# A change to a kernel

A Trainium2 kernel in raw Bass. Each change is traced through the code before it is run; then its result is given, and at the end why.

## The inputs

From the reference program:

~~~python
D_MODEL = 2048
BATCH = 1
SEQ = 256
DEPTH = 1
PLE_DIM = 256
MIX_WIDTH = D_MODEL
LRU_WIDTH = MIX_WIDTH // 2
LRU_BLOCKS = 16
LRU_BLOCK_DIM = LRU_WIDTH // LRU_BLOCKS
CONV_WIDTH = 4
LRU_C = 8.0
HEAD_DIM = 64
N_HEADS = (MIX_WIDTH - LRU_WIDTH) // HEAD_DIM
N_KV = 4
HEADS_PER_KV = N_HEADS // N_KV
KV_W = N_KV * HEAD_DIM
CMP_LEN = 32
CMP_STRIDE = 16
CMP_HIDDEN = 256
SEL_BLOCK = 64
N_SELECT = 16
N_LOCAL_FORCED = 2
WINDOW = 512
Q_BLOCK = 128
SEL_Q_CHUNK = 32
N_BUCKETS = 32
MAX_DISTANCE = 128
D_FF = 4 * D_MODEL
NORM_EPS = 1e-6
NEG_INF = -1e30
FORCE_SCORE = 1e4
IN_SIZES = (LRU_WIDTH, LRU_WIDTH, N_HEADS * HEAD_DIM, KV_W, KV_W, KV_W, KV_W, KV_W, KV_W, 3 * N_HEADS)
IN_DIM = sum(IN_SIZES)
SPLIT_POINTS = tuple(int(v) for v in np.cumsum(IN_SIZES)[:-1])
DEPTH_2 = 2
CTX_LEN = 256
GRID_W = 64
D_MIX = D_MODEL
ATT_WIDTH = D_MIX // 2
POOL_WIDTH = D_MIX // 4
CONV_WIDTH_2 = D_MIX - ATT_WIDTH - POOL_WIDTH
ATT_HEADS = 8
ATT_HD = ATT_WIDTH // (2 * ATT_HEADS)
def setup_inputs(seed=0):
    out = dict(first_inputs(seed))
    for name, value in second_inputs(seed + 1).items():
        if name != "x":
            out[name + "_2"] = value
    return out
def setup_inputs(seed=0):
    import zlib
    import numpy as np
    out = dict(_drawn_inputs(seed))
    spreads = {}
    factors = {'lru_ba': 8.0,
     'lru_bx': 8.0,
     'cmp_pe_k': 5.624,
     'b_mod_2': 5.995,
     'norm_g_2': 6.825,
     'lambda_q1_2': 8.0,
     'lambda_k1_2': 7.837,
     'lambda_q2_2': 64.0,
     'lambda_k2_2': 64.0,
     'subln_g_2': 22.844,
     'pool_scale_2': 8.0,
     'b_dw_2': 55.855,
     'conv_ln_g_2': 39.476,
     'conv_ln_b_2': 64.0}
    for name, (base, spread) in spreads.items():
        noise = np.random.default_rng([zlib.crc32(name.encode()), seed]).standard_normal(out[name].shape)
        drawn = base * np.exp(spread * noise) if base else spread * noise
        out[name] = jnp.asarray(drawn.astype(out[name].dtype))
    for name, factor in factors.items():
        out[name] = (out[name] * factor).astype(out[name].dtype)
    return out
~~~

## The kernel

This version passes the check below. Parts that the changes do not touch are left out, as marked.

~~~python
from contextlib import ExitStack
import numpy as np
import concourse.bass as bass
from concourse import mybir
F32 = mybir.dt.float32
F32R = mybir.dt.float32r
ALU = mybir.AluOpType
ACT = mybir.ActivationFunctionType
AX = mybir.AxisListType
P = 128
SEQ = 256
TB = SEQ // P
D = 2048
KT = D // P
CH = 512
UK = 4
UPC = KT // UK
# ... lines 18 to 20 left out
GATES = 48
# ... lines 22 to 29 left out
MODCH = 3 * D // CH
MODSS = 2 * D // CH
# ... lines 32 to 37 left out
MODB = [(0, MODSS + i) for i in range(MODCH - MODSS)] + [(1, i) for i in range(MODCH)]
VEC_TILES = 5
C_MIXPRE, C_MLPPRE, C_GLRU, C_GNSA, C_NG2, C_CONVW, C_CONVB, C_LAM = 0, 16, 32, 40, 48, 80, 112, 120
C_BA, C_BX, C_PSCALE, C_BDW, C_LNG, C_LNB, C_C, C_CCTX = 128, 136, 144, 152, 160, 168, 176, 192
C_BMOD, C_PEK, C_PEV = 256, 352, 368
C_DW = 384
# ... lines 44 to 49 stand in the diff
    n = 255 - np.arange(CH)
    pos = np.maximum(n, 0)
    large = 16 + (np.log(np.maximum(pos, 1).astype(np.float32) / np.float32(16)) / np.float32(np.log(8.0))
                  * np.float32(16)).astype(np.int32)
# ... lines 54 to 61 left out
    for half, p in enumerate((t // 64, t % 64)):
        ang = p.astype(np.float32)[:, None] * inv[None, :]
        cos[:, 32 * half:32 * half + 32] = np.concatenate([np.cos(ang)] * 2, 1)
        sin[:, 32 * half:32 * half + 32] = np.concatenate([-np.sin(ang), np.sin(ang)], 1)
    rcount = np.zeros((4, SEQ), np.float32)
    for g, w in enumerate((2, 4, 8, 16)):
# ... lines 68 to 73 left out
def build(nc, I, out):
    ctx = ExitStack()
    with ctx:
# ... lines 77 to 91 left out
        ones = sb("ones", [P, P])
# ... lines 93 to 97 left out
        stat = sb("stat", [P, 16])
# ... lines 99 to 111 left out
        with region(0) as st:
            h = sb("h", [P, TB, D], F32, st)
            raw = sb("raw", [P, UPC, UK, CH], F32, st)
            ax_hi = sb("ax_hi", [P, KT, SEQ], F32R, st)
            ax_lo = sb("ax_lo", [P, KT, SEQ], F32R, st)
# ... lines 117 to 138 left out
        with region(AY) as st:
# ... lines 140 to 147 left out
            with ExitStack() as st2_:
# ... lines 149 to 152 left out
                thT = sb("thT", [P, 8, SEQ], F32, st2_)
# ... lines 154 to 170 left out
        zgT = modp_a[0:GATES, 0:SEQ]
# ... lines 172 to 261 left out
        with region(182272) as st:
            modp_b = sb("modp_b", [P, CH], F32, st)[:, :]
# ... lines 264 to 289 left out
        ps = ctx.enter_context(nc.psum_tensor("ps", [P, 8, CH], F32))
# ... lines 291 to 320 left out
        BY = {ph.name: ph for ph in PH}
# ... lines 322 to 340 left out
        for sm in (1, 0):
            PREPS.append(dict(
                name=f"m2_1{sm}", src=(h, xa)[sm], kt=KT, rms=True, mat=eye, xn=xa,
                junk=(zst[:, 0].rearrange("p a b -> p (a b)"), W1.e[:, :, :, :].rearrange("p a b c -> p (a b c)"))[sm],
                hi=(ax_hi, ay_hi)[sm], lo=(ax_lo, ay_lo)[sm], off=0, tmp=tmp,
                scale=lambda k, sm=sm: modc[:, 1, sm, 1, k:k + 1], shift=lambda k, sm=sm: modc[:, 1, sm, 0, k:k + 1], units=0))
        t, nr, nt = 0, 0, 0
        for pr in PREPS:
            pr["t0"], pr["r0"], pr["n0"] = t, nr, nt
            t += pr["kt"] // 2
            nt += pr["kt"] // 2 if pr["tmp"] is not None else 0
# ... lines 352 to 355 left out
        def steps(name):
            return range(PR[name]["kt"] // 2)
        class Unit:
            def __init__(self, ph, i, u, r, s, p, a):
# ... lines 360 to 366 stand in the diff
                ph = BY[name]
                k = done.get(name, 0)
                done[name] = k + 1
                if ph.split and k % UPC == 0:
                    a_ += 2
                out_.append(Unit(ph, k // UPC, k % UPC, r_, s_ if ph.split else None, None if ph.split else p_, a_))
                s_, p_ = s_ + (1 if ph.split else 0), p_ + (0 if ph.split else 1)
            return out_
        order = []
        for n in range(37):
            order += ["in1" if n < 36 else "in1g"] + ["mod0"] * sum(at.count(n) for at in MOD0_AT)
# ... lines 378 to 384 stand in the diff
        HAND = laid(order)
        SPLIT = [x for x in HAND if x.s is not None]
        def of(name):
            return [x for x in HAND if x.ph.name == name]
        IN1, MOD0, CTX0, CMP, PP = of("in1") + of("in1g"), of("mod0"), of("in2_0c"), of("cmp"), of("pp")
        MOD1 = of("mod1")
        OUT1, MLP, GATE, X0 = of("out1"), of("mlp"), of("gate"), of("in2_0x")
# ... lines 392 to 395 left out
        ROWS = [m_ for m_, (l, col) in enumerate(MODB) if col >= MODSS]
        COLS = [m_ for m_, (l, col) in enumerate(MODB) if col < MODSS]
        def before(those, m_):
            return len([i for i in those if i < m_])
        def chunk(xs, i):
            return xs[UPC * i:UPC * i + UPC]
# ... lines 402 to 411 left out
        def half(x, b):
            return x.a + b, (x.a + b) % 3
# ... lines 414 to 426 left out
        raw_in = [sem(f"raw_in{i}") for i in range(UPC)]
        plain_used = sem("plain_used")
        hi_ready, lo_ready = sem("hi_ready"), sem("lo_ready")
        unit_used = sem("unit_used")
        half_done, half_out = sem("half_done"), sem("half_out")
# ... lines 432 to 438 left out
        const_in, ones_set = sem("const_in"), sem("ones_set")
# ... lines 440 to 453 left out
        def wcols(ph, i):
            if isinstance(i, int):
                return slice(ph.col0 + i * CH, ph.col0 + i * CH + ph.width)
            return bass.ds(i * CH + ph.col0, CH)
# ... lines 458 to 470 left out
        def ev(name):
            if name not in one_shot:
                one_shot[name] = sem(name)
            return one_shot[name]
# ... lines 475 to 515 left out
        def _(sp):
            sp.dma_start(eye[:, :], I["k_eye"]).then_inc(ev("x_in0"), 16)
            sp.dma_start(h[:, :, 0:CH], x_rows[:, :, 0:CH]).then_inc(ev("x_in0"), 16)
            for n, x in enumerate(HAND):
# ... lines 520 to 527 stand in the diff
                        sp.dma_start(dst, src).then_inc(const_in, 16)
                if n >= UPC:
                    prev = HAND[n - UPC]
                    if prev.s is not None:
# ... lines 532 to 538 stand in the diff
                elif x.ph.name == "in1g":
                    sp.dma_start(used(raw[:, x.slot], x).rearrange("p (k n) -> p k n", n=GATES), x.ph.w[:, :, wcols(x.ph, 0)])\
                      .then_inc(raw_in[x.slot], 16)
                elif x.ph.kind == "pp":
                    sp.dma_start(raw[:, x.slot, 0:2, :], I["ple_proj"][0].rearrange("(k p) n -> p k n", p=P)[
                        :, :, x.u * CH:x.u * CH + CH]).then_inc(raw_in[x.slot], 16)
                elif x.ph.kind == "modb":
                    l, col = MODB[x.i]
                    sp.dma_start(raw[:, x.slot], w_mod[l][:, UK * x.u:UK * x.u + UK, col * CH:col * CH + CH])\
                      .then_inc(raw_in[x.slot], 16)
                elif x.ph.name == "mlp":
# ... lines 550 to 554 left out
                    sp.dma_start(raw[:, x.slot], src).then_inc(raw_in[x.slot], 16)
                else:
                    sp.dma_start(raw[:, x.slot], x.ph.w[:, UK * x.k:UK * x.k + UK, wcols(x.ph, x.col)])\
                      .then_inc(raw_in[x.slot], 16)
            for n, (b, c_) in enumerate(((0, slice(0, CH)), (0, slice(CH, 3 * CH)), (0, slice(3 * CH, D)), (1, slice(3 * CH, D)))):
                sp.wait_ge(ev("fin_ready"), n + 1)
                sp.dma_start(out[0, b * P:b * P + P, c_], h[:, b, c_]).then_inc(ev("out_done"), 16)
            sp.wait_ge(ev("out_done"), 16 * 5)
        @block.tensor
        def _(pe):
            mm = nc.tensor.matmul
            def prep(name, groups=None):
                for g in groups or steps(name):
                    pr, g, n = group(name, g)
                    if pr["rms"] and g == 0 and "late" not in pr:
                        pe.wait_ge(xn_ready, 2 * pr["r0"] + 2)
                    if n >= 4:
                        pe.wait_ge(a_lo, n - 3)
                    for k in range(2):
                        for b in range(TB):
                            src = pr["xn"][:, b, (2 * g + k) * P:(2 * g + k) * P + P]
                            dst = ps[:, 4 + n % 4, (k * TB + b) * P:(k * TB + b + 1) * P]
                            if pr["mat"] is eye:
                                ins = nc.tensor.transpose(dst, src, eye[:, :])
                            else:
                                ins = mm(dst, src, flip[:, :], start=True, stop=True)
# ... lines 581 to 587 stand in the diff
                    if b == 0:
                        pe.wait_ge(lo_ready, 2 * x.s + kh + 1)
                    if x.u == 0 and a >= 3 and kh == 0:
                        pe.wait_ge(half_out, a - 2)
                    if i == 2 and middle is not None:
                        middle()
                    tt = slice(b * P, b * P + P)
                    dst = ps[:, bank, :]
                    for k in range(2 * kh, 2 * kh + 2):
                        kk, nth = UK * x.k + k, UK * x.u + k
                        mm(dst, hi_[:, kk, tt], whi[:, x.s % 2, k, :], start=(nth == 0), stop=False)
                        mm(dst, hi_[:, kk, tt], wlo[:, x.s % 2, k, :], start=False, stop=False)
                        ins = mm(dst, lo_[:, kk, tt], whi[:, x.s % 2, k, :], start=False, stop=(nth == KT - 1))
                    if x.u == UPC - 1 and (b, kh) == (0, 1):
                        ins.then_inc(half_done, 1)
                    if b == 1:
                        ins.then_inc(unit_used, 1)
            def gates_unit(x, A):
                pe.wait_ge(lo_ready, 2 * x.s + 2)
                pe.wait_ge(half_out, x.a - 1)
# ... lines 608 to 611 left out
                for k in range(KT):
                    c_ = slice(k * w, k * w + w)
# ... lines 614 to 617 left out
                ins.then_inc(unit_used, 2)
            def mod_products(y, bank):
                pe.wait_ge(raw_in[y.slot], y.landed)
                for k in range(UK):
                    ins = mm(ps[32 * k:32 * k + 32, bank, :], cvec[:, UK * y.u + k, :], raw[:, y.slot, k],
                             start=(y.u == 0), stop=(y.u == UPC - 1))
                ins.then_inc(plain_used, 1)
            def mod_columns(modp, bank):
                for j in range(4):
                    ins = mm(ps[:, bank, 2 * j:2 * j + 2], modp[:, j * P:j * P + P], sel[:, :], start=True, stop=True)
                ins.then_inc(ev("modc_sum"), 1)
            AX_, AY_ = (ax_hi, ax_lo), (ay_hi, ay_lo)
# ... lines 630 to 637 stand in the diff
                prep("mix1", range(4, 8))
                yield 1
                pe.wait_ge(const_in, 16 * N_VEC)
                pe.wait_ge(ev("vec_cols"), 1)
# ... lines 642 to 650 left out
            def lru():
                for src, chunks, slot in ((zu, 2, 9), (zg, 4, 17)):
                    yield slot
                    pe.wait_ge(ev("vec_cols"), 4)
                    pe.wait_ge(half_out, 2 * chunks)
# ... lines 656 to 674 left out
                pe.wait_ge(ones_set, 3)
                pe.wait_ge(ev("lru_sig"), 16)
                for j in range(8):
                    if j % 4 == 0:
                        pe.wait_ge(ev("lru_ysq"), j // 4 + 1)
                    ins = mm(ps[:, 4, 0:SEQ], ones[:, :], aT[:, j, :], start=(j == 0), stop=(j == 7))
# ... lines 681 to 683 left out
                prep("m2_01", range(0, 2))
                yield 35
                prep("m2_01", range(2, 4))
                yield 36
                prep("m2_01", range(4, 8))
            early, beside = Beside(vectors()), Beside(lru())
            for n, x in enumerate(IN1):
                if n < UPC:
                    pe.wait_ge(a_lo, PR["mix1"]["t0"] + 2 * (n + 1))
                done = [m_ for m_, at in enumerate(MOD0_AT) if n == at[3] + 1]
# ... lines 694 to 703 stand in the diff
                        if y.p == 0:
                            pe.wait_ge(ev("cvec_ready"), 1)
                        elif y.u == 0:
                            pe.wait_ge(ev("modc_set"), y.i)
                        mod_products(y, 3)
                beside(n)
            def nsa():
                yield 0
                pe.wait_ge(half_out, 20)
                pe.wait_ge(ev("modc_set"), MODSS)
                pe.wait_ge(a_lo, PR["m2_01"]["t0"] + 8)
                for b in range(TB):
                    ins = nc.tensor.transpose(ps[:, 7, b * GATES:b * GATES + GATES], zgT[:, b * P:b * P + P], eye[0:GATES, 0:GATES])
# ... lines 717 to 740 left out
                for x in CMP:
# ... lines 742 to 745 left out
                    pe.wait_ge(raw_in[x.slot], x.landed)
# ... lines 747 to 959 left out
            for n, x in enumerate(MLP):
                q, j = x.i // 8, x.i % 8
                if x.u == 2 and 1 <= j <= 4:
                    turn(x, j - 1)
                if x.i == 0:
                    pe.wait_ge(a_lo, PR["mlp"]["t0"] + 2 * (x.u + 1))
# ... lines 966 to 979 stand in the diff
                    else:
                        mm(ps[0:2, 3, :], sel[:, :], modp_b, start=True, stop=True).then_inc(ev("modc_sum"), 1)
                beside(n)
                if n == 120:
# ... lines 984 to 989 left out
            def heads(l, W, xs):
                at = {n: (l + (n in SHARED)) * k for n, k in TOTAL.items()}
                end = lambda p: chunk(xs, p)[0].a + 2
                for n in range(54):
                    yield n + 1
                    if n - 3 in S_AT:
# ... lines 996 to 999 left out
                        if j % 8 == 0:
                            pe.wait_ge(half_out, end((AT_V0, AT_V1)[j // 8]))
# ... lines 1002 to 1019 left out
            def mixing(l, W, xs):
                at = {n: (l + (n in SHARED)) * k for n, k in TOTAL.items()}
                end = lambda p: chunk(xs, p)[0].a + 2
                for n in range(54):
# ... lines 1024 to 1031 left out
                    if n == 12:
                        pe.wait_ge(half_out, end(AT_U))
# ... lines 1034 to 1050 left out
                    if n in TURNS:
# ... lines 1052 to 1057 left out
                        elif src == "c":
                            pe.wait_ge(half_out, chunk(CTX1, i // 2)[0].a + 2)
# ... lines 1060 to 1089 left out
                    if n in (46, 47):
                        pe.wait_ge(half_out, end((AT_GP, AT_GC)[n - 46]))
# ... lines 1092 to 1124 left out
            def small(i):
                y = PP[i]
                pe.wait_ge(raw_in[y.slot], y.landed)
# ... lines 1128 to 1134 left out
            mix0, mix1 = Beside(mixing(0, W0, X0)), Beside(mixing(1, W1, X1))
            heads0, heads1 = Beside(heads(0, W0, X0)), Beside(heads(1, W1, X1))
            for n, x in enumerate(REST):
# ... lines 1138 to 1147 left out
                if x in O0[0:UPC] + O1[0:UPC]:
                    pe.wait_ge(ev("yT_lo"), 7 * (x in O1) + (7 if x.u == UPC - 1 else 5))
# ... lines 1150 to 1163 left out
        def _(act):
# ... lines 1165 to 1176 left out
            def prep(name, groups=None):
                for g in groups or steps(name):
                    pr, g, n = group(name, g)
                    if pr["units"] and g == 0:
                        act.wait_ge(unit_used, 2 * pr["units"])
                    k = pr["off"] + 2 * g
                    if pr["tmp"] is None:
                        act.wait_ge(t_psum, n + 1)
                        src = ps[:, 4 + n % 4, :].rearrange("p (k t) -> p k t", k=2)
                        if pr["scale"] is None:
                            ins = A(pr["hi"][:, k:k + 2, :], src, ACT.Copy)
                        else:
                            for k_ in range(2):
                                ins = A(pr["hi"][:, k + k_, :], src[:, k_], ACT.Copy, scale=pr["scale"](2 * g + k_))
                        ins.then_inc(a_hi, 1)
                        continue
# ... lines 1193 to 1200 stand in the diff
            def root(n):
                act.wait_ge(ev("rms_sum"), n + 1)
                A(rinv[:, n, :], rinv[:, n, :], ACT.Sqrt, bias=epsc[:, 0:1], scale=1.0 / D).then_inc(ev("rms_root"), 1)
            def mod_part(m_, y, modp, bank):
                act.wait_ge(plain_used, y.p + 1)
                if m_:
                    act.wait_ge(ev("modc_sum"), m_)
                A(modp, ps[:, bank, :], ACT.Copy).then_inc(ev("modp_in"), 1)
            def mod_row(m_):
                k = before(ROWS, m_)
                act.wait_ge(ev("modc_sum"), MODSS + m_ + 1)
                if k >= 2:
                    act.wait_ge(mod_out[k % 2], 16 * (k // 2))
                A(modst_b[:, k % 2, :], ps[0:2, 3, :], ACT.Copy).then_inc(ev("mod_row"), 1)
            act.dma_start(vmix[:, :], rows(I["norm_mix_pre"][0])).then_inc(ev("x_in0"), 16)
# ... lines 1216 to 1221 stand in the diff
            prep("mix1", range(2, 4))
            hand_split(IN1[1])
            prep("mix1", range(4, 8))
            halves = [slice(0, 4), slice(4, 8)]
            def lru():
# ... lines 1227 to 1235 left out
                for hf in range(2):
                    yield 18 + 2 * hf
                    for i, (dst, b0, cb) in enumerate(((rT, 4, C_BA), (igT, 6, C_BX))):
# ... lines 1239 to 1251 left out
                for hf, hs in enumerate(halves):
                    yield 24 + hf
                    act.wait_ge(ev("lru_q"), hf + 1)
                    A(thT[:, hs, :], thT[:, hs, :], ACT.Sqrt).then_inc(ev("lru_sqrt"), 1)
                for hf, hs in enumerate(halves):
                    yield 27 + 2 * hf
                    act.wait_ge(ev("lru_y"), hf + 1)
                    A(aT[:, hs, :], xc[:, hs, :], ACT.Square).then_inc(ev("lru_ysq"), 1)
# ... lines 1260 to 1269 left out
            def early():
# ... lines 1271 to 1273 left out
                act.wait_ge(ones_set, 4)
# ... lines 1275 to 1277 left out
                act.wait_ge(ones_set, 5)
# ... lines 1279 to 1302 left out
            act.wait_ge(half_out, 18)
            def nsa():
                yield 0
                for b in range(TB):
                    for i, src in enumerate((0, 1, 2, 4)):
                        A(kdup[b][:, 4 * i:4 * i + 4, 0, :], k4(b, src), ACT.Copy).then_inc(ev("nsa_dup"), 1)
                yield 1
                act.wait_ge(unit_used, 2 * IN1[-1].s + 2)
                for hs in halves:
                    A(ax_hi[:, hs, :], thT[:, hs, :], ACT.Copy).then_inc(ev("lru_hi"), 1)
                yield 3
                act.wait_ge(ev("nsa_gr"), 2)
                A(gsig[:, :, :], ps[:, 7, 0:TB * GATES].rearrange("p (b n) -> p b n", b=TB), ACT.Sigmoid).then_inc(ev("nsa_gs"), 1)
# ... lines 1316 to 1320 left out
                for n in range(len(BATCH) + 3):
# ... lines 1322 to 1335 left out
                    if 2 <= n < len(BATCH) + 2:
# ... lines 1337 to 1342 left out
                        if att == 0:
                            A(PT[0:NCMP, 0:4, :].rearrange("p a b -> p (a b)"), ps[0:NCMP, 5, :], ACT.Copy).then_inc(ev("S_PT"), 1)
# ... lines 1345 to 1356 left out
            def squares(xs, i, n):
                for b in range(TB):
                    a, bank = half(chunk(xs, i)[0], b)
                    act.wait_ge(unit_used, 2 * chunk(xs, i)[3].s + 2) if b else act.wait_ge(half_done, a // 2 + 1)
# ... lines 1361 to 1378 left out
            def hT_part(c):
                act.wait_ge(hT_psum, c + 1)
                act.wait_ge(unit_used, 2 * MLP[32 * (c // 4)].s)
                A(ay_hi[:, UK * (c % 4):UK * (c % 4) + UK, :].rearrange("p (a b) c -> p a (b c)", b=2), ps[:, 4:6, :],
                  ACT.Copy).then_inc(hT_hi, 1)
            def down_squares(i):
                for b in range(TB):
                    act.wait_ge(half_out, chunk(MLP, 28 + i)[0].a + b + 1)
# ... lines 1387 to 1391 left out
            def context():
# ... lines 1393 to 1395 left out
                for n in range(5, 128):
# ... lines 1397 to 1414 left out
                    if n in C_TURNS:
                        m_ = C_TURNS.index(n)
                        act.wait_ge(ev("e_T"), 3 + m_)
                        A(cqk[:, m_ % 4 // 2, 2 * (m_ % 2):2 * (m_ % 2) + 2, :], pair(6), ACT.Copy).then_inc(ev("e_c"), 1)
# ... lines 1419 to 1427 left out
                    if n - 3 in S_CTX:
# ... lines 1429 to 1432 left out
                        A(caT[:, :], ps[:, 7, 0:SEQ], ACT.Copy).then_inc(ev("d_aTc"), 1)
# ... lines 1434 to 1466 left out
                    if n == 112:
                        act.wait_ge(ev("c_poolo"), 2)
                        A(ax_hi[:, 8:12, :], cgpr[:, :, :], ACT.Copy).then_inc(ev("e_hi"), 1)
                        act.wait_ge(ev("c_y"), 2)
                        A(ax_hi[:, 12:16, :], cgcT[:, :, :], ACT.Copy).then_inc(ev("e_hi"), 1)
                    if n in (113, 117):
                        act.wait_ge(ev("d_yT"), (n - 109) // 4)
                        for i in range(2):
                            hd = n - 113 + 2 * i
                            A(ax_hi[:, hd:hd + 2, :], pair(6 + i), ACT.Copy, scale=csub[:, 0:1]).then_inc(ev("e_hi"), 1)
            beside = Beside(context())
            for n, x in enumerate(MLP):
                if n >= 2:
                    hand_split(x)
# ... lines 1481 to 1490 stand in the diff
                for b in range(TB):
                    a, bank = half(chunk(GATE, i)[0], b)
                    act.wait_ge(unit_used, 2 * chunk(GATE, i)[3].s + 2) if b else act.wait_ge(half_done, a // 2 + 1)
                    if i >= 2:
                        act.wait_ge(gate_mul, 2 * (i - 2) + b + 1)
                    A(zst[:, i % 2, b], ps[:, bank, :], ACT.Sigmoid).then_inc(half_out, 1)
            def mixing(l, W, xs):
                at = {n: (l + (n in SHARED)) * k for n, k in TOTAL.items()}
                for n in range(54):
                    yield n
                    if n == 8:
                        act.wait_ge(half_out, chunk(CTX1, 3)[0].a + 2) if l else act.wait_ge(ev("kv_in"), 32)
                        A(W.vc[:, :, :], vcr[:, :, :], ACT.Copy).then_inc(ev("d_in"), 1)
# ... lines 1504 to 1515 left out
                    if n in TURNS:
# ... lines 1517 to 1523 left out
                        A(dst, pair(7), ACT.Copy).then_inc(ev("d_Tc"), 1)
# ... lines 1525 to 1540 left out
                    if n - 2 in S_AT:
# ... lines 1542 to 1545 left out
                        A(W.aT[:, j % 2, :], ps[:, 5, :], ACT.Copy).then_inc(ev("d_aTc"), 1)
# ... lines 1547 to 1572 left out
                    if n == 48:
                        act.wait_ge(ev("c_poolo"), at["c_poolo"] + 2)
                        A(W.hi[:, 8:12, :], gpr[:, :, :], ACT.Copy).then_inc(ev("y_hi"), 1)
                    if n in (49, 50):
                        i = n - 49
                        act.wait_ge(ev("c_y"), at["c_y"] + i + 1)
                        A(W.hi[:, 12 + 2 * i:14 + 2 * i, :], W.gcT[:, 2 * i:2 * i + 2, :], ACT.Copy).then_inc(ev("y_hi"), 1)
# ... lines 1580 to 1585 left out
            def rows_out(xs, i, dst, f=ACT.Copy):
                for b in range(TB):
                    a, bank = half(chunk(xs, i)[0], b)
                    if i == 0 and b == 0:
                        act.wait_ge(half_out, a)
                    act.wait_ge(unit_used, 2 * chunk(xs, i)[3].s + 2) if b else act.wait_ge(half_done, a // 2 + 1)
                    A(dst[:, b, :], ps[:, bank, :], f).then_inc(half_out, 1)
# ... lines 1593 to 1606 left out
            mix0, mix1 = Beside(mixing(0, W0, X0)), Beside(mixing(1, W1, X1))
# ... lines 1608 to 1656 left out
        def _(dve):
# ... lines 1658 to 1667 left out
            def prep(name, groups=None):
                for g in groups or steps(name):
                    pr, g, n = group(name, g)
                    if pr["tmp"] is None:
                        dve.wait_ge(a_hi, n + 1)
                        k = pr["off"] + 2 * g
                        src = ps[:, 4 + n % 4, :].rearrange("p (k t) -> p k t", k=2)
                        if pr["scale"] is None:
                            ins = V.tensor_tensor(pr["lo"][:, k:k + 2, :], src, f32v(pr["hi"][:, k:k + 2, :]), ALU.subtract)
                        else:
                            for k_ in range(2):
                                ins = V.scalar_tensor_tensor(out=pr["lo"][:, k + k_, :], in0=src[:, k_], scalar=pr["scale"](2 * g + k_),
                                                             in1=f32v(pr["hi"][:, k + k_, :]), op0=ALU.mult, op1=ALU.subtract)
                        ins.then_inc(a_lo, 1)
                        continue
                    dve.wait_ge(t_psum, n + 1)
                    if n >= 4:
                        dve.wait_ge(a_lo, n - 3)
                    for k in range(2):
                        kk = 2 * g + k
                        src = ps[:, 4 + n % 4, k * SEQ:k * SEQ + SEQ]
                        if pr["shift"] is None:
                            ins = V.tensor_scalar(pr["tmp"][:, n % 4, k], src, pr["scale"](kk), None, ALU.mult)
                        else:
                            ins = V.tensor_scalar(pr["tmp"][:, n % 4, k], src, pr["scale"](kk), pr["shift"](kk), ALU.mult, ALU.add)
                    ins.then_inc(t_tmp, 1)
# ... lines 1694 to 1716 left out
            halves = [slice(0, 4), slice(4, 8)]
            def lru():
                yield 5
                dve.wait_ge(a_lo, PR["mix1"]["t0"] + 8)
# ... lines 1721 to 1771 left out
                for hf, hs in enumerate(halves):
# ... lines 1773 to 1779 left out
                    V.tensor_tensor(xc[:, hs, :], rT[:, hs, :], gT[:, hs, :], ALU.mult).then_inc(ev("lru_y"), 1)
# ... lines 1781 to 1794 left out
            def keep(j):
                for b in range(TB):
                    a = 2 * j + b
                    dve.wait_ge(unit_used, 8 * j + 8) if b else dve.wait_ge(half_done, j + 1)
                    V.tensor_scalar(kept(j)[:, b], ps[:, a % 3, :], rinv[:, 5, b:b + 1], None, ALU.mult).then_inc(half_out, 1)
            def early():
                yield 1
                for b in range(TB):
                    dve.wait_ge(rms_ready, b + 1)
                    V.reciprocal(rinv[:, 5, b:b + 1], stat[:, 2 + b:3 + b]).then_inc(xn_ready, 1)
# ... lines 1805 to 1821 left out
            def mod_set(l, m_, count):
                bm = cols[:, C_BMOD + 48 * l:C_BMOD + 48 * l + 2 * KT]
                dve.wait_ge(ev("modc_sum"), count)
                k0 = 4 * (m_ % 4)
                for sm in range(2):
                    col = ps[:, 3, sm:8:2]
                    if m_ < 4:
                        ins = V.tensor_tensor(modc[:, l, sm, 0, k0:k0 + 4], col, bm[:, k0:k0 + 4], ALU.add)
                    else:
                        link(V.scalar_tensor_tensor(out=modc[:, l, sm, 1, k0:k0 + 4], in0=col, scalar=1.0,
                                                    in1=bm[:, KT + k0:KT + k0 + 4], op0=ALU.add, op1=ALU.add))
                        ins = V.tensor_tensor(modc[:, l, sm, 1, k0:k0 + 4], modc[:, l, sm, 1, k0:k0 + 4],
                                              cols[:, C_NG2 + KT * l + k0:C_NG2 + KT * l + k0 + 4], ALU.mult)
                ins.then_inc(ev("modc_set"), 1)
            def mod_columns():
                for m_ in range(MODSS):
                    yield MOD0_AT[m_][3] + 1
                    mod_set(0, m_, m_ + 1)
            steps_ = [Beside(early()), Beside(mod_columns()), Beside(lru())]
# ... lines 1841 to 1851 stand in the diff
                for b in range(TB):
                    ins = V.tensor_scalar(zgt[:, b, :], ps[:, 7, b * GATES:b * GATES + GATES], rinv[:, 5, b:b + 1], None, ALU.mult)
                ins.then_inc(ev("zgt_in"), 1)
                for b in range(TB):
                    for i, src in enumerate((0, 1, 2, 4)):
                        V.tensor_copy(kdup[b][:, 4 * i:4 * i + 4, 1, :], zkv[:, b, src].rearrange("p (g d) -> p g d", d=64))\
                            .then_inc(ev("nsa_dup2"), 1)
                dve.wait_ge(ev("nsa_qT"), 1)
                dve.wait_ge(a_lo, PR["m2_01"]["t0"] + 8)
# ... lines 1861 to 1876 stand in the diff
                            for e in range(2):
                                rows = slice(64 * e, 64 * e + 64)
                                kt_ = kT[rows, 4 * kv:4 * kv + 4, e:SEQ]
                                src = bass.AP(kt_.tensor, kt_.offset, [list(kt_.ap[0]), [2, 16], [SEQ, 4], [16, NCMP]])
# ... lines 1881 to 1936 left out
            def evacuated(xs, i, b):
                x = chunk(xs, i)
                dve.wait_ge(unit_used, 2 * x[3].s + 2) if b else dve.wait_ge(half_done, x[0].a // 2 + 1)
                return ps[:, half(x[0], b)[1], :]
            def to_memory(xs, i):
# ... lines 1942 to 1944 left out
                for b in range(TB):
                    stage_ = zsc[:, zi % 2, b] if xs is CTX0 else zst[:, zi % 2, b]
                    V.tensor_copy(stage_, evacuated(xs, i, b)).then_inc(half_out, 1)
# ... lines 1948 to 1953 left out
            def gained(i):
                if i == 0:
                    dve.wait_ge(ev("gb_in"), 16)
                for b in range(TB):
                    src = evacuated(OUT1, i, b)
                    dve.wait_ge(ev("post_sq"), 2 * i + b + 1)
                    V.tensor_tensor(yb[:, b, i * CH:i * CH + CH], src, gain[0][:, i * CH:i * CH + CH], ALU.mult).then_inc(half_out, 1)
# ... lines 1961 to 1985 left out
            def hT_part(c):
                dve.wait_ge(hT_hi, c + 1)
                V.tensor_tensor(ay_lo[:, UK * (c % 4):UK * (c % 4) + UK, :].rearrange("p (a b) c -> p a (b c)", b=2), ps[:, 4:6, :],
                                f32v(ay_hi[:, UK * (c % 4):UK * (c % 4) + UK, :]).rearrange("p (a b) c -> p a (b c)", b=2),
                                ALU.subtract).then_inc(hT_lo, 1)
            def evac_mlp(i):
                q, j = i // 8, i % 8
                for b in range(TB):
                    src = evacuated(MLP, i, b)
                    if j < 4:
# ... lines 1996 to 1998 left out
                        V.tensor_scalar(zst[:, c % 2, b], src, rinv[:, 1, b:b + 1], 0.0, ALU.mult, ALU.max).then_inc(half_out, 1)
                    else:
                        dst = yb[:, b, (j - 4) * CH:(j - 3) * CH]
                        if q == 0:
                            V.tensor_copy(dst, src).then_inc(half_out, 1)
                        else:
                            V.tensor_tensor(dst, src, dst, ALU.add).then_inc(half_out, 1)
# ... lines 2006 to 2013 left out
            def context():
                for n in range(128):
# ... lines 2016 to 2031 left out
                    if n - 2 in S_CTX:
# ... lines 2033 to 2038 left out
                        V.scalar_tensor_tensor(out=ce[:, 0, :], in0=ce[:, 1, :], scalar=cst[:, s_, 6:7],
                                               in1=ce[:, 0, :], op0=ALU.mult, op1=ALU.subtract).then_inc(ev("d_a"), 1)
# ... lines 2041 to 2046 left out
                    if n == 85:
# ... lines 2048 to 2051 left out
                        V.tensor_tensor(cbv[:, :, :], cbv[:, :, :], cln[:, 0, :].unsqueeze(1).broadcast_to([P, 4, SEQ]),
                                        ALU.subtract).then_inc(ev("e_mu"), 1)
# ... lines 2054 to 2075 left out
                    if n == 113:
                        for i, t_ in enumerate((cgpr, cgcT)):
                            dve.wait_ge(ev("e_hi"), i + 1)
                            V.tensor_tensor(ax_lo[:, 8 + 4 * i:12 + 4 * i, :], t_[:, :, :], f32v(ax_hi[:, 8 + 4 * i:12 + 4 * i, :]),
                                            ALU.subtract).then_inc(ev("e_lo"), 1)
                    if n in (114, 118):
                        for i in range(2):
                            hd = n - 114 + 2 * i
                            dve.wait_ge(ev("e_hi"), 3 + hd // 2)
                            V.scalar_tensor_tensor(out=ax_lo[:, hd:hd + 2, :], in0=ps[:, 6 + i, :].rearrange("p (g t) -> p g t", g=2),
                                                   scalar=csub[:, 0:1], in1=f32v(ax_hi[:, hd:hd + 2, :]),
                                                   op0=ALU.mult, op1=ALU.subtract).then_inc(ev("e_lo"), 1)
            early, beside = Beside(c_maxima()), Beside(context())
            for n, x in enumerate(MLP):
                early(n - 2)
                if n >= 2:
                    if n % 4 == 1:
# ... lines 2093 to 2100 stand in the diff
                if n % 4 == 3 and 1 <= x.i % 8 <= 4:
                    hT_part(x.i // 8 * 4 + x.i % 8 - 1)
            def gated(i):
                for b in range(TB):
                    dve.wait_ge(half_out, chunk(GATE, i)[0].a + b + 1)
                    if b == 0:
                        dve.wait_ge(plain_used, PP[i].p + 1)
                    c_ = slice(i * CH, i * CH + CH)
                    link(V.tensor_tensor(zst[:, i % 2, b], zst[:, i % 2, b], ps[:, 4 + 2 * (i % 2) + b, :], ALU.mult))
                    V.tensor_tensor(h[:, b, c_], h[:, b, c_], zst[:, i % 2, b], ALU.add).then_inc(gate_mul, 1)
            def scaled(i):
                c_ = slice(i * CH, i * CH + CH)
# ... lines 2113 to 2115 left out
            def ctx_residual(i):
# ... lines 2117 to 2120 left out
                dve.wait_ge(half_out, a)
                for b in range(TB):
                    V.tensor_tensor(ft[b], evacuated(F1, i, b), fgate[:, c_], ALU.mult).then_inc(half_out, 1)
                for b in range(TB):
                    dve.wait_ge(half_out, a + b + 1)
# ... lines 2126 to 2136 left out
            def mixing(l, W, xs):
                at = {n: (l + (n in SHARED)) * k for n, k in TOTAL.items()}
                end = lambda p: chunk(xs, p)[0].a + 2
                def gated_heads(i):
                    dve.wait_ge(half_out, end((AT_GA0, AT_GA1)[i]))
# ... lines 2142 to 2147 left out
                def heads_low(i):
                    for m_ in range(2):
                        dve.wait_ge(ev("y_hi"), at["y_hi"] + 4 + 2 * i + m_)
                        hd = 4 * i + 2 * m_
                        V.scalar_tensor_tensor(out=W.lo[:, hd:hd + 2, :],
                                               in0=ps[:, (5, 3)[i] + m_, :].rearrange("p (g t) -> p g t", g=2),
                                               scalar=subcol[:, 0:1], in1=f32v(W.hi[:, hd:hd + 2, :]),
                                               op0=ALU.mult, op1=ALU.subtract).then_inc(ev("yT_lo"), 1)
                for n in range(54):
                    yield n
                    if n - 1 in S_AT:
# ... lines 2159 to 2164 left out
                        V.scalar_tensor_tensor(out=W.e[:, j % 2, 0, :], in0=W.e[:, j % 2, 1, :], scalar=stx[:, s_, 6:7],
                                               in1=W.e[:, j % 2, 0, :], op0=ALU.mult, op1=ALU.subtract).then_inc(ev("d_a"), 1)
# ... lines 2167 to 2187 left out
                    if n == 42:
                        dve.wait_ge(ev("c_s1"), at["c_s1"] + 1)
                        link(V.tensor_scalar(W.ln[:, 0, :], ps[:, 7, 0:SEQ], 1.0 / 512, None, ALU.mult))
                        V.tensor_tensor(bvx[:, :, :], bvx[:, :, :], W.ln[:, 0, :].unsqueeze(1).broadcast_to([P, 4, SEQ]),
                                        ALU.subtract).then_inc(ev("c_mu"), 1)
# ... lines 2193 to 2200 left out
                    if n == 48:
# ... lines 2202 to 2206 left out
                        V.tensor_tensor(W.lo[:, 8:12, :], gpr[:, :, :], f32v(W.hi[:, 8:12, :]), ALU.subtract).then_inc(ev("yT_lo"), 1)
# ... lines 2208 to 2214 left out
                    if n in (49, 50):
                        i = n - 49
                        dve.wait_ge(ev("y_hi"), at["y_hi"] + 2 + i)
                        V.tensor_tensor(W.lo[:, 12 + 2 * i:14 + 2 * i, :], W.gcT[:, 2 * i:2 * i + 2, :],
                                        f32v(W.hi[:, 12 + 2 * i:14 + 2 * i, :]), ALU.subtract).then_inc(ev("yT_lo"), 1)
# ... lines 2220 to 2243 left out
            early1, mix1 = Beside(maxima(1, W1)), Beside(mixing(1, W1, X1))
# ... lines 2245 to 2298 left out
        def _(pool):
# ... lines 2300 to 2302 left out
            def prep(name, groups=None):
                for g in groups or steps(name):
                    pr, g, n = group(name, g)
                    k = pr["off"] + 2 * g
                    pool.wait_ge(a_hi, n + 1)
                    nc.gpsimd.tensor_tensor(pr["lo"][:, k:k + 2, :], pr["tmp"][:, n % 4], f32v(pr["hi"][:, k:k + 2, :]),
                                            ALU.subtract).then_inc(a_lo, 1)
# ... lines 2310 to 2330 left out
            def store_ctx(chunks):
                for i in chunks:
                    zi = i
                    pool.wait_ge(half_out, chunk(CTX0, i)[0].a + 2)
# ... lines 2335 to 2348 left out
            pool.wait_ge(a_lo, PR["mlp"]["t0"] + 8)
# ... lines 2350 to 2361 left out
            def window_sums():
# ... lines 2363 to 2374 left out
                TT(cd[:, :, :], cd[:, :, :], cup[:, :, 8:8 + SEQ], ALU.subtract).then_inc(ev("c_pool"), 1)
# ... lines 2376 to 2409 left out
            def ctx_loads(i):
                cs = slice(2 * CH * i, 2 * CH * i + 2 * CH)
# ... lines 2412 to 2416 left out
            def ctx_store(i):
                pool.wait_ge(ev("f_done"), i + 1)
                c_ = slice((i % 2) * CH, (i % 2) * CH + CH)
                dma(c1_d.rearrange("(b p) n -> p b n", p=P)[:, :, i * CH:i * CH + CH], fctx[:, :, c_]).then_inc(ev("f_out"), 16)
            for i in range(8 * FF_Q):
                if i == 1:
                    pool.wait_ge(ev("e_T"), 1)
# ... lines 2424 to 2430 stand in the diff
                        dma(mod_d[l][:, col * CH:col * CH + CH], modst_b[:, k % 2, :]).then_inc(mod_out[k % 2], 16)
                if i % 8 < 4:
                    c = i // 8 * 4 + i % 8
                    for b in range(TB):
                        pool.wait_ge(half_out, chunk(MLP, i)[0].a + b + 1)
# ... lines 2436 to 2438 left out
            for zp in range(2):
                pool.wait_ge(mod_out[zp], 16 * len(ROWS) // 2)
# ... lines 2441 to 2457 left out
            def mixing(l, W, xs):
# ... lines 2459 to 2461 left out
                pool.wait_ge(unit_used, 2 * (F1, CTX1)[l][-1].s + 2)
# ... lines 2463 to 2465 left out
                pool.wait_ge(half_out, end(AT_B))
# ... lines 2467 to 2479 left out
                TT(W.d[:, :, :], W.d[:, :, :], up[:, :, 8:8 + SEQ], ALU.subtract).then_inc(ev("c_pool"), 1)
# ... lines 2481 to 2486 left out
                for p in (AT_Q0, AT_K0, AT_Q1, AT_K1):
                    x4 = W.rows[p][:, :, :].rearrange("p b (h f) -> p b h f", h=8)
                    x6 = W.rows[p][:, :, :].rearrange("p b (h r a f) -> p b h r a f", h=8, r=2, a=2)
                    pool.wait_ge(half_out, end(p))
# ... lines 2491 to 2548 left out
~~~

## The check

Each version is built for the chip and then run in the instruction-level simulator with its race detector on. The run must end, and the outputs must be finite and agree with the reference within bounds. A version can fail by a data race, a semaphore race, a deadlock, NaN or inf, wrong values, a read of memory that it has not written, or a refusal by the build. The simulator fills memory that was never written with NaN and refuses most reads of bytes that still belong to an earlier tile.

## Change 1, to the kernel above

~~~diff
--- before.py
+++ after.py
@@ -44,6 +44,7 @@
 LAM_INIT = [0.8 - 0.6 * float(np.exp(-0.3 * l)) for l in range(2)]
 BATCH = [(att, g, tb) for g in range(4) for att in range(3) for tb in range(TB)]
 N_VEC, N_CONST = 1 + 18 + 2, 4 + 4
+MOD1_AT = 4
 MOD0_AT = [(3 + 4 * m, 4 + 4 * m, 5 + 4 * m, 5 + 4 * m) for m in range(8)]
 def host_constants():
     eye = np.eye(P, dtype=np.float32)
@@ -360,7 +361,7 @@
                 self.ph, self.i, self.u, self.r, self.s, self.p, self.a = ph, i, u, r, s, p, a
                 self.k = KORD[u] if ph.name in ("out2_0", "out2_1") else u
                 self.col = ORD[i] if ph.name in ("in2_0x", "in2_1x") else i
-                self.slot, self.landed = r % UPC, 16 * (r // UPC + 1)
+                self.slot, self.landed = r % UPC, 16 * (r // UPC + (2 if r % UPC == 1 else 1))
         def laid(order):
             out_, done, s_, p_, a_ = [], {}, 0, 0, -2
             for r_, name in enumerate(order):
@@ -378,7 +379,7 @@
         order += ["in2_0c"] * 5 + ["cmp", "in2_0c", "in2_0c"] * 4 + ["in2_0c"] * 35
         order += ["out1"] * 16 + ["in2_0c"] * 4
         for n in range(128):
-            order += ["mlp"] + (["mod1"] * 2 if n < 7 * len(MODB) and n % 7 in (1, 4) else [])
+            order += ["mlp"] + (["mod1"] * 2 if MOD1_AT <= n < 7 * len(MODB) + MOD1_AT and (n - MOD1_AT) % 7 in (1, 4) else [])
         order += ["out2_0c"] * 8 + ["gate", "gate", "pp", "gate", "gate"] * 4 + ["out2_0c"] * 8
         for l in range(2):
             order += (["in2_1c"] * 16 if l else []) + [f"in2_{l}x"] * 52 + [f"out2_{l}"] * 16
@@ -520,8 +521,10 @@
                 if n == 1:
                     sp.wait_ge(ev("x_in0"), 48)
                     sp.dma_start(h[:, :, CH:2 * CH], x_rows[:, :, CH:2 * CH]).then_inc(ev("x_in1"), 16)
+                    sp.wait_ge(raw_in[1], 16)
+                    sp.wait_ge(raw_in[0], 16)
+                if n == 2:
                     sp.dma_start(h[:, :, 2 * CH:D], x_rows[:, :, 2 * CH:D]).then_inc(ev("x_in2"), 16)
-                    sp.wait_ge(raw_in[0], 16)
                 if n == UPC:
                     sp.wait_ge(ones_set, 2)
                     for dst, src in small[8:]:
@@ -532,7 +535,11 @@
                         sp.wait_ge(lo_ready, 2 * prev.s + 2)
                     else:
                         sp.wait_ge(plain_used, prev.p + 1)
-                if x.ph.kind == "cmp":
+                if n == 0:
+                    for kh in range(2):
+                        ks = slice(2 * kh, 2 * kh + 2)
+                        sp.dma_start(raw[:, 0, ks], x.ph.w[:, ks, wcols(x.ph, x.col)]).then_inc(raw_in[1 - kh], 16)
+                elif x.ph.kind == "cmp":
                     src = I["cmp_w1_k" if x.u < 2 else "cmp_w1_v"][0].rearrange("(k p) n -> p k n", p=P)
                     sp.dma_start(raw[:, x.slot].rearrange("p a b -> p (a b)").rearrange("p (k n) -> p k n", n=256),
                                  src[:, 8 * (x.u % 2):8 * (x.u % 2) + 8, :]).then_inc(raw_in[x.slot], 16)
@@ -581,7 +588,7 @@
                     ins.then_inc(t_psum, 1)
             def hand_unit(x, A, middle=None):
                 hi_, lo_ = A
-                by_rows = x.u in (0, UPC - 1)
+                by_rows = x.u in (0, UPC - 1) and x.s > 0
                 for i in range(2 * TB):
                     b, kh = (i // 2, i % 2) if by_rows else (i % 2, i // 2)
                     a, bank = half(x, b)
@@ -630,8 +637,6 @@
             pe.wait_ge(ev("x_in0"), 48)
             nc.tensor.transpose(ps[:, 3, 0:KT], vmix[:, :], eye[0:KT, 0:KT]).then_inc(ev("vec_T"), 1)
             prep("mix1", range(0, 2))
-            pe.wait_ge(ev("x_in1"), 16)
-            prep("mix1", range(2, 4))
             def vectors():
                 yield 0
                 pe.wait_ge(ev("x_in2"), 16)
@@ -694,10 +699,13 @@
                 def total():
                     pe.wait_ge(ev("modp_in"), done[0] + 1)
                     mod_columns(modp_a, 3)
+                def second():
+                    pe.wait_ge(ev("x_in1"), 16)
+                    prep("mix1", range(2, 4))
                 if x.ph.name == "in1g":
                     gates_unit(x, AX_)
                 else:
-                    hand_unit(x, AX_, total if done else None)
+                    hand_unit(x, AX_, total if done else second if n == 0 else None)
                 early(n)
                 for m_, at in enumerate(MOD0_AT):
                     for y in MOD0[4 * m_ + at.index(n):4 * m_ + at.index(n) + at.count(n)] if n in at else []:
@@ -966,14 +974,14 @@
                 if j == 4:
                     pe.wait_ge(hT_lo, q * 4 + x.u + 1)
                 hand_unit(x, AX_ if j < 4 else AY_)
-                m_, at = n // 7, n % 7
-                if m_ < len(MODB) and at in (1, 4):
+                m_, at = (n - MOD1_AT) // 7, (n - MOD1_AT) % 7
+                if 0 <= m_ < len(MODB) and at in (1, 4):
                     if at == 1 and m_:
                         pe.wait_ge(ev("modc_set"), MODSS + before(COLS, m_))
                         pe.wait_ge(ev("mod_row"), before(ROWS, m_))
                     for u in ((0, 1) if at == 1 else (2, 3)):
                         mod_products(MOD1[4 * m_ + u], 3)
-                elif m_ < len(MODB) and at == 5:
+                elif 0 <= m_ < len(MODB) and at == 5:
                     pe.wait_ge(ev("modp_in"), MODSS + m_ + 1)
                     if m_ in COLS:
                         mod_columns(modp_b, 3)
@@ -1193,8 +1201,11 @@
                     act.wait_ge(t_tmp, n - pr["t0"] + pr["n0"] + 1)
                     A(pr["hi"][:, k:k + 2, :], pr["tmp"][:, n % 4], ACT.Copy).then_inc(a_hi, 1)
             def hand_split(x):
-                act.wait_ge(raw_in[x.slot], x.landed)
                 for kh in range(2):
+                    if x.s == 0:
+                        act.wait_ge(raw_in[1 - kh], 16)
+                    elif kh == 0:
+                        act.wait_ge(raw_in[x.slot], x.landed)
                     if x.s >= 2:
                         act.wait_ge(unit_used, 2 * (x.s - 2) + kh + 1)
                     A(part(whi[:, x.s % 2], x, kh), part(raw[:, x.slot], x, kh), ACT.Copy).then_inc(hi_ready, 1)
@@ -1216,6 +1227,8 @@
             act.wait_ge(ones_set, 2)
             for dst, src in small[0:8]:
                 act.dma_start(dst, src).then_inc(const_in, 16)
+            act.wait_ge(ones_set, 3)
+            A(stat[:, 15:16], ones[:, 0:1], ACT.Copy)
             act.wait_ge(ev("vec_cols"), 1)
             prep("mix1", range(0, 2))
             hand_split(IN1[0])
@@ -1481,10 +1494,11 @@
                 beside(n - 2)
                 if n % 4 == 3 and 1 <= x.i % 8 <= 4:
                     hT_part(x.i // 8 * 4 + x.i % 8 - 1)
-                if n % 7 == 6 and n // 7 < len(MODB):
-                    mod_part(MODSS + n // 7, MOD1[4 * (n // 7) + 3], modp_b, 3)
-                if n % 7 == 1 and n // 7 - 1 in ROWS:
-                    mod_row(n // 7 - 1)
+                m_, at = (n - MOD1_AT) // 7, (n - MOD1_AT) % 7
+                if at == 6 and 0 <= m_ < len(MODB):
+                    mod_part(MODSS + m_, MOD1[4 * m_ + 3], modp_b, 3)
+                if at == 1 and m_ - 1 in ROWS:
+                    mod_row(m_ - 1)
                 if n % 4 == 2 and x.i > 28:
                     down_squares(x.i - 29)
             def sigmoids(i):
@@ -1841,11 +1855,12 @@
             for n, x in enumerate((IN1 + CTX0[0:2])[2:]):
                 if n >= 3 and n % 4 == 3:
                     keep(n // 4)
+                if x is CTX0[1]:
+                    dve.wait_ge(unit_used, 2 * IN1[-1].s + 2)
+                    V.tensor_copy(zgT, ps[0:GATES, half(IN1[-1], 0)[1], 0:SEQ]).then_inc(half_out, TB)
                 hand_low(x)
                 for beside in steps_:
                     beside(n)
-            dve.wait_ge(unit_used, 2 * IN1[-1].s + 2)
-            V.tensor_copy(zgT, ps[0:GATES, half(IN1[-1], 0)[1], 0:SEQ]).then_inc(half_out, TB)
             def nsa():
                 yield 0
                 dve.wait_ge(ev("nsa_gr"), 1)
@@ -1861,16 +1876,14 @@
                 V.tensor_copy(qT[:, :, :].rearrange("p (a b) t -> p a (b t)", b=2), ps[:, 3:7, :]).then_inc(ev("nsa_qc"), 1)
                 for half_ in range(2):
                     yield 1 + half_
-                    if half_ == 1:
-                        for i, hs in enumerate(halves):
-                            dve.wait_ge(ev("lru_hi"), i + 1)
-                            ins = V.tensor_tensor(ax_lo[:, hs, :], thT[:, hs, :], f32v(ax_hi[:, hs, :]), ALU.subtract)
-                        link(ins)
                     dve.wait_ge(ev("nsa_kT"), half_ + 1)
                     if half_ == 0:
                         dve.wait_ge(t_psum, PR["m2_01"]["t0"] + 8)
                     V.tensor_copy(kT[:, 8 * half_:8 * half_ + 8, :].rearrange("p (a b) t -> p a (b t)", b=2),
                                   ps[:, 3:7, :]).then_inc(ev("nsa_kc"), 1)
+                    hs = halves[half_]
+                    dve.wait_ge(ev("lru_hi"), half_ + 1)
+                    link(V.tensor_tensor(ax_lo[:, hs, :], thT[:, hs, :], f32v(ax_hi[:, hs, :]), ALU.subtract))
                     if half_ == 0:
                         dve.wait_ge(ev("nsa_kc"), 1)
                         for kv in range(2):
@@ -2093,8 +2106,9 @@
                         evac_mlp(n // 4 - 1)
                     hand_low(x)
                 beside(n - 2)
-                if n % 7 == 1 and n // 7 - 1 in COLS:
-                    mod_set(1, MODB[n // 7 - 1][1], MODSS + n // 7)
+                m_, at = (n - MOD1_AT) // 7, (n - MOD1_AT) % 7
+                if at == 1 and m_ - 1 in COLS:
+                    mod_set(1, MODB[m_ - 1][1], MODSS + m_)
                 if n == 122:
                     dve.wait_ge(ev("pT_psum"), 1)
                     V.tensor_copy(pT, ps[:, 3, :].rearrange("p (k t) -> p k t", k=2)).then_inc(ev("pT_ready"), 1)
@@ -2424,7 +2438,7 @@
                     dma(crcn[:, :, :].rearrange("p g t -> p (g t)"), everywhere(I["k_rcount"].rearrange("g t -> (g t)"), 4 * SEQ))\
                         .then_inc(ev("e_in"), 16)
                 for m_ in ROWS:
-                    if i == (7 * m_ + 8) // 4 + 1:
+                    if i == (7 * m_ + MOD1_AT + 8) // 4 + 1:
                         l, col = MODB[m_]
                         k = before(ROWS, m_)
                         pool.wait_ge(ev("mod_row"), k + 1)
~~~

### Trace

1. The hunks, in order.
- H1: new constant `MOD1_AT = 4`.
- H2: `landed` of slot 1 rises by 16.
- H3: the `mod1` units move four `mlp` units later in `order`.
- H4: SP waits on `raw_in[1]` and `raw_in[0]` at n == 1; the `x_in2` load moves to n == 2.
- H5: unit 0 loads as two halves, kh 0 on `raw_in[1]`, kh 1 on `raw_in[0]`.
- H6: `by_rows` is false for s == 0.
- H7, H8: `prep("mix1", range(2, 4))` on PE moves into `middle` of unit 0 (banks 6, 7).
- H9: PE `mod1` steps shift by 4 (bank 3).
- H10: `hand_split` waits per half for s == 0.
- H11: ScalarE waits `ones_set` 3 and copies `ones[:, 0:1]` to `stat[:, 15:16]`.
- H12: `mod_part`, `mod_row` shift by 4.
- H13: the `zgT` copy moves ahead of `hand_low(CTX0[1])`.
- H14: the `ax_lo` subtraction splits, one half after each `kT` copy.
- H15, H16: `mod_set` and the GpSimd `mod_d` store shift by 4.

2. H2, H4, H5, H10, counts. `raw_in[1]`: first half of unit 0 gives 16; unit r = 1 gives 32, formula 16·(0+2) = 32; r = 5 gives 48 = 16·(1+2). `raw_in[0]`: second half gives 16, r = 4 gives 32 = 16·(1+1). Can two loads in flight fill one count? The Trainium skill, DMA: Bandwidth & Descriptors, warns that with a shared semaphore a later DMA's early increments can meet the wait. `sp.wait_ge(raw_in[1], 16)` stands before the load of unit 1, so the semaphore rests at exactly 16 first. Unit 4 is issued after `lo_ready >= 2`. `hand_split` kh 0 waits `raw_in[1] >= 16` and reads rows 0:2, which that DMA writes; kh 1 waits `raw_in[0]`, rows 2:4. VectorE `hand_low` is left out.

3. H6 to H8. Unit 0 is the first entry of `order`, so r = 0, s = 0, a = 0, banks 0 and 1. Order (b, kh): (0,0), (1,0), middle, (0,1), (1,1). `lo_ready` 1 is awaited at i = 0 and 2 at i = 2; `unit_used` rises at i = 1 and 3, as for u = 1, 2. With a < 3 no `half_out` wait depends on row order. The unit reads `ax` tiles 0..3, covered by `a_lo >= t0 + 2`. Does the later prep close a cycle? ScalarE runs prep(0,2), `hand_split(IN1[0])`, prep(2,4), so `hi_ready` 1 needs no group 2. The line `if b == 0: pe.wait_ge(lo_ready, ...)` follows `a, bank = half(x, b)` and precedes `middle()`, so at i = 2 PE needs `lo_ready >= 2` before it transposes groups 2 and 3. That holds only if VectorE runs both halves of `hand_low(IN1[0])` before its prep(2,4); that VectorE order is left out. The transposes write banks 6, 7, apart from the open groups in 0, 1. `done` is empty at n = 0 because at[3]+1 ≥ 6. `x_in2` at n == 2 follows only DMA waits.

4. H11. Both operands are fp32 SBUF columns, legal on ScalarE. `ones[:, 0:1]` is read after `ones_set >= 3`, the value PE also awaits before its matmul with `ones`. Who else touches `stat[:, 15]`? The printed uses are `stat[:, 2 + b:3 + b]`, columns 2 and 3. The other users of `stat`, and the incrementer of `ones_set`, are left out. The neighbours are DMA issues before and copies into `ax_hi` after, on other bytes.

5. H3, H9, H12, H15, H16. `MODB` has 4 + 12 = 16 entries; ROWS = 0..3, 12..15; COLS = 4..11. Loads fall at n = 5, 8, 12, 15, ... 110, 113 (< 116), 64 units. PE: m_ = 0 products at 5 and 8, sum at 9; m_ = 15 at 110, 113, 114. ScalarE: `mod_part` at 10 ... 115; `mod_row(0)` at 12, `mod_row(15)` at 117. Negative cases: n = 0..3 give m_ = −1, at = 3..6, all guarded by `0 <= m_`; n = 5 gives m_ − 1 = −1, not in ROWS or COLS. Does PE's wait at n = 9 on `modp_in`, raised at ScalarE's n = 10, deadlock? ScalarE's `hand_split(MLP[10])` needs `unit_used` of MLP[8] only, the same offset at every m_. `mod_set` for m_ − 1 = 4 runs at n = 40 with count 13, the 13th `modc_sum`. Bank 3's last `mod1` read is at 117, ahead of the `pT` use near 120 to 122, whose PE lines are left out. GpSimd: m_ = 0 at i = 4, m_ = 3 at 9, m_ = 15 at 117 // 4 + 1 = 30 < 32, so all eight stores are issued. A cycle through `mod_out`? `mod_row(2)` at n = 26 needs the store at i = 4; that iteration follows the i = 3 wait on chunk 3, evacuated at n = 17. `mod_row(14)` at 110 needs m_ = 12 at i = 25, after chunk 24 evacuated at n = 101. Both lie earlier. The unprinted `context` steps keep their n while bank 3 users move.

6. H13. IN1 has 37 units; `in1g` has s = 36, a = 18, bank 0. The loop list holds 35 + 2 entries, CTX0[1] at n = 36; `keep(8)` runs at n = 35 and brings `half_out` to 18. The copy waits `unit_used >= 74`. `gates_unit` needs `lo_ready >= 74` (loop n = 34) and `half_out >= 17` (`keep(8)`), both earlier, and then adds 2 to reach 74. `half_out` then goes to 20 in the same order. `zgT` aliases `modp_a`, last read by `mod_columns` for m_ = 7 in the middle of unit 34. Matmuls start and complete in program order (the Trainium skill, PSUM — Partial Sum Buffer), so the increment on the last gates matmul covers that read. ScalarE's last write of `modp_a` precedes it through `modp_in`. The steps `beside(36)` now follow the copy; the last printed `mod_set` yield is 34.

7. H14. The subtraction writes `ax_lo[:, 0:4]` after `lru_hi >= 1`, which follows `unit_used >= 74`, so IN1's reads of `ax_lo` are over; `in2_0c` follows, and its operands are left out, with the ScalarE write to `ax_hi` behind the same wait. Deadlock? `lru_hi` comes at ScalarE's yield 1, behind `nsa_dup` copies and that wait alone. The removed block's two waits reappear, one per half, and each write now carries `link`. The first half newly reads `thT` earlier; `lru_hi` follows ScalarE's own read of the finished `thT`. The moved wait on `nsa_kc` 1 still guards the `kT` reads.

8. Weighing. No printed line yields a certain fault. Possible ones, all on unseen lines, in order of meeting: a cycle at step 3 if VectorE's prep(2,4) precedes `hand_low(IN1[0])`; another access to `stat[:, 15]`; a bank 3 clash late in the MLP loop. The riskiest new access on printed lines is the load of unit 1 onto `raw_in[1]`, closed by `sp.wait_ge(raw_in[1], 16)` with the raised `landed`. The version is expected to pass.

Verdict before the run: it passes the check (chance of passing: 66 in 100).

### Result

The version passed the check. It also gave the right result on a Trainium2 chip.

## Why change 1 passed

A near version failed with a semaphore race:

~~~text
SemaphoreRace: SP (I-59) waits for semaphore $100 raw_in0 >= 16, which can be met by SP (I-54) (incremented it to 16) and also by SP (I-55) (incremented it to 32): on hardware the wait may pass after either.
~~~

From that version to this one:

~~~diff
--- before.py
+++ after.py
@@ -362,5 +362,5 @@
                 self.k = KORD[u] if ph.name in ("out2_0", "out2_1") else u
                 self.col = ORD[i] if ph.name in ("in2_0x", "in2_1x") else i
-                self.slot, self.landed = r % UPC, 16 * (r // UPC + (2 if r % UPC == 0 else 1))
+                self.slot, self.landed = r % UPC, 16 * (r // UPC + (2 if r % UPC == 1 else 1))
         def laid(order):
             out_, done, s_, p_, a_ = [], {}, 0, 0, -2
@@ -522,4 +522,5 @@
                     sp.wait_ge(ev("x_in0"), 48)
                     sp.dma_start(h[:, :, CH:2 * CH], x_rows[:, :, CH:2 * CH]).then_inc(ev("x_in1"), 16)
+                    sp.wait_ge(raw_in[1], 16)
                     sp.wait_ge(raw_in[0], 16)
                 if n == 2:
@@ -538,5 +539,5 @@
                     for kh in range(2):
                         ks = slice(2 * kh, 2 * kh + 2)
-                        sp.dma_start(raw[:, 0, ks], x.ph.w[:, ks, wcols(x.ph, x.col)]).then_inc(raw_in[0], 16)
+                        sp.dma_start(raw[:, 0, ks], x.ph.w[:, ks, wcols(x.ph, x.col)]).then_inc(raw_in[1 - kh], 16)
                 elif x.ph.kind == "cmp":
                     src = I["cmp_w1_k" if x.u < 2 else "cmp_w1_v"][0].rearrange("(k p) n -> p k n", p=P)
@@ -1203,5 +1204,5 @@
                 for kh in range(2):
                     if x.s == 0:
-                        act.wait_ge(raw_in[0], 16 * kh + 16)
+                        act.wait_ge(raw_in[1 - kh], 16)
                     elif kh == 0:
                         act.wait_ge(raw_in[x.slot], x.landed)
~~~

The weak place is the first weight load, now split into two DMAs that are in flight together. In the near version both ended in `.then_inc(raw_in[0], 16)`. The message names SP's wait for `raw_in0 >= 16` (I-59), which I-54 (to 16) and I-55 (to 32), the two halves, can each meet: they are the only loads onto `raw_in[0]` that SP issues ahead of that wait.

The deciding rule is in the Trainium skill, DMA: Bandwidth & Descriptors: when two DMAs in flight share a semaphore, the later one's early increments can fill the count before the earlier one has landed. ScalarE's `act.wait_ge(raw_in[0], 16 * kh + 16)` at kh = 0 could thus likely have read rows 0:2 of `raw` stale on a chip (not run).

This version gives each half its own semaphore, `raw_in[1 - kh]`, and `hand_split` waits on the matching one. `raw_in[1]` is shared with unit 1's load; `sp.wait_ge(raw_in[1], 16)` ahead of that load keeps the two apart. The extra 16 in `landed` moves from slot 0 to slot 1: unit 1 lands at 32, unit 5 at 48, unit 4 at 32 on `raw_in[0]`. In the original kernel unit 0 was a single DMA, alone on `raw_in[0]`.

The trace in hindsight. Step 2 decided it: one semaphore per half, `sp.wait_ge(raw_in[1], 16)` before unit 1's load, and counts 32, 48, 32. Step 7 was false in one detail: it calls the wait on `nsa_kc` 1 moved, but the diff leaves that line in place and only inserts the `ax_lo` subtraction ahead of it; the wait does still guard the `kT` reads. Step 7's claim that `lru_hi` stands behind the `nsa_dup` copies and one wait alone is not shown, since the ScalarE loop that runs between the yields of `nsa` is left out. Steps 3 to 7 rested partly on left-out lines: VectorE's order of `hand_low(IN1[0])` and its prep of groups 2 and 3, the other users of `stat`, the PE lines for `pT` and `context`, the matmul lines of `gates_unit`, and the operands of `in2_0c`. The pass settles these doubts for the simulated run: no cycle at `lo_ready >= 2`, no race on `stat[:, 15]`, no clash in bank 3 late in the MLP loop.

To carry over. When one load is split into several DMAs in flight together, check that each part awaited separately has its own semaphore, that a borrowed semaphore is awaited to its full 16 before its next DMA is issued, and that every later count on it is raised by 16.
